# A change to a kernel

A Trainium2 kernel in raw Bass. Each change is traced through the code before it is run; then its result is given, and at the end why.

## The inputs

From the reference program:

~~~python
D_MODEL = 1024
BATCH = 1
SEQ = 512
DEPTH = 1
CHUNK = 64
N_META = 16
BLOCK = math.gcd(N_META, CHUNK)
N_MIXERS = 2
N_LAYERS_A = (DEPTH + N_MIXERS - 1) // N_MIXERS
N_LAYERS_B = DEPTH // N_MIXERS
EPS = 1e-6
D_FF = 2816
A_HEADS = 8
A_DK = D_MODEL // 2 // A_HEADS
A_DV = D_MODEL // A_HEADS
A_CONV = 4
A_QK = A_HEADS * A_DK
A_V = A_HEADS * A_DV
A_COLS = 2 * A_QK + 2 * A_V + 2 * A_HEADS
B_HEADS = 8
B_DK = 128
B_DV = D_MODEL // B_HEADS
B_F = B_HEADS * B_DK
B_I = B_HEADS * B_DV
B_COLS = 2 * B_F + 2 * B_I
MLA_HEADS = 8
Q_LORA_RANK = 256
KV_LORA_RANK = 128
QK_NOPE_DIM = 64
QK_ROPE_DIM = 32
V_HEAD_DIM = 64
MLA_SCALE = (QK_NOPE_DIM + QK_ROPE_DIM) ** -0.5
Q_BLOCK = 128
RET_HEADS = 8
RET_HEAD_DIM = 64
RET_CHUNK = 128
D_MIX = MLA_HEADS * V_HEAD_DIM + RET_HEADS * RET_HEAD_DIM
ROPE_THETA = 10000.0
D_IN = sum(IN_SIZES)
SPLIT_POINTS = tuple(int(s) for s in np.cumsum(IN_SIZES)[:-1])
_drawn_inputs = setup_inputs
def setup_inputs(seed=0):
    out = dict(first_inputs(seed))
    for name, value in second_inputs(seed + 1).items():
        if name != "x":
            out[name + "_2"] = value
    return out
def setup_inputs(seed=0):
    import zlib
    import numpy as np
    out = dict(_drawn_inputs(seed))
    spreads = {}
    factors = {'a_conv_b': 3.867,
     'ffn1_norm_2': 8.0,
     'mix_norm_2': 5.395,
     'q_norm_2': 8.0,
     'kv_norm_2': 8.0,
     'ffn2_norm_2': 23.261}
    for name, (base, spread) in spreads.items():
        noise = np.random.default_rng([zlib.crc32(name.encode()), seed]).standard_normal(out[name].shape)
        drawn = base * np.exp(spread * noise) if base else spread * noise
        out[name] = __import__('jax').numpy.asarray(drawn.astype(out[name].dtype))
    for name, factor in factors.items():
        out[name] = (out[name] * factor).astype(out[name].dtype)
    return out
~~~

## The kernel

This version passes the check below. Parts that the changes do not touch are left out, as marked.

~~~python
from contextlib import ExitStack
import numpy as np
import concourse.bass as bass
from concourse import mybir
F32 = mybir.dt.float32
F32R = mybir.dt.float32r
I32 = mybir.dt.int32
ACT = mybir.ActivationFunctionType
ALU = mybir.AluOpType
AX_X = mybir.AxisListType.X
P = 128
D = 1024
KD = D // P
META = 16
SEQ = 512
TOK = META + SEQ
# ... lines 17 to 21 left out
HEADS = 8
# ... lines 23 to 36 left out
NCONV = 4
HID_IN_XLO = 6
NFAST = KF - NCONV
# ... lines 40 to 42 left out
SPLIT = {1: 3, 2: 1}
# ... lines 44 to 62 left out
def constants():
# ... lines 64 to 70 left out
    def swap(name, rows, half):
        for m in rows:
            first = (m % (2 * half)) < half
            c[m + half if first else m - half, CONST[name].start + m] = -1.0 if first else 1.0
# ... lines 75 to 89 left out
def program(nc, dram, out, stop=99):
# ... lines 91 to 96 left out
    def region_parts(first, parts):
        with ExitStack() as r:
            common = {n: r.enter_context(nc.sbuf_tensor(n, s, dt)) for n, s, dt in first}
# ... lines 100 to 159 left out
    ps = ctx.enter_context(nc.psum_tensor("ps", [P, 8, 512], F32))
# ... lines 161 to 174 left out
    def bank(b, n, rows=P):
# ... lines 176 to 208 left out
    FFNS = [
        dict(gate=f_in[0], gc=0, up=f_in[0], uc=DFF, down=f_out[0], n=TOK, norm=("norm_gains", 0), post=8),
        dict(gate=f_in[1], gc=0, up=f_in[1], uc=DFF, down=f_out[1], n=SEQ, norm=("norm_gains", 32), post=40),
        dict(gate=dram["ffn1_w_gate_2"][0], gc=0, up=dram["ffn1_w_up_2"][0], uc=0, down=dram["ffn1_w_down_2"][0],
             n=SEQ, norm=("ffn1_norm_2", 0), post=None),
        dict(gate=dram["ffn2_w_gate_2"][0], gc=0, up=dram["ffn2_w_up_2"][0], uc=0, down=dram["ffn2_w_down_2"][0],
             n=SEQ, norm=("ffn2_norm_2", 0), post=None),
# ... lines 216 to 235 left out
    FAST = dict(mult=7, w_hi=7, kept=3, w_sum=4, w_lo_dve=3, w_lo_pool=4, A21=1, silu=1, c22=1, gate=1)
    FAST_AT = dict(M1=("mult", 1), M5=("mult", 2), M6=("mult", 4), M2=("mult", 5), M3=("mult", 6), M7=("mult", 7),
                   M4=("mult", 10), hi_A11=("w_hi", 1), hi_S1=("w_hi", 2), hi_S2=("w_hi", 4), hi_A12=("w_hi", 5),
                   hi_S4=("w_hi", 6), hi_S3=("w_hi", 7), hi_A22=("w_hi", 10), m1_kept=("kept", 1), m5_kept=("kept", 2),
                   u2_kept=("kept", 3), S1=("w_sum", 1), S2=("w_sum", 2), S4=("w_sum", 3), S3=("w_sum", 4),
                   lo_S1=("w_lo_dve", 1), lo_S2=("w_lo_dve", 2), lo_S4=("w_lo_dve", 3), lo_A11=("w_lo_pool", 1),
                   lo_A12=("w_lo_pool", 3), lo_S3=("w_lo_pool", 4), lo_A22=("w_lo_pool", 6), A21=("A21", 1),
                   silu=("silu", 1), c22=("c22", 1), gate=("gate", 1))
    norm_s, out_s = sems("norm", NORM), sems("out", OUTP)
    res_s = sems("res", ["t_ready", "h_ready"])
    ffn_s = sems("ffn", ["gate_scaled", "silu_done", "banks_free", "hid", "hid_hi", "hid_ready",
                         "x_ready", "x_diff", "x_hi", "x_lo"])
    fast_s = sems("fast", FAST)
    r_s = sems("rms", ["sums", "root", "recip", "spread", "ready"])
# ... lines 250 to 257 left out
    ffn_at = [dict(gate_scaled=NCONV * i, silu_done=NCONV * i, banks_free=(NCONV + 2) * i, hid=KF * i, hid_hi=KF * i,
                   hid_ready=KF * i, x_ready=2 * i, x_diff=4 * i, x_hi=7 * i, x_lo=7 * i)
# ... lines 260 to 265 left out
    r_at = [dict(sums=before_r[i], root=before_r[i], recip=before_r[i], spread=before_r[i],
                 ready=sum(2 if j in R_TOK else 0 if j in R_HALVED else 1 for j in range(i))) for i in range(10)]
    a1 = sems("mlstm", ["const", "z_ready", "conv_done", "qk_ready", "pad", "gates_read", "neg_abs", "softplus",
                        "rows_ready", "rows_exp", "v_ready", "rows_turned", "cols_ready", "bc_done", "E_ready", "E_masked",
                        "og_raw", "og_ready", "k_turned", "q_spread", "kd_ready", "qd_ready", "dots", "S_ready", "U_done",
                        "state_ready", "num_done", "den_ready", "scaled", "y_turned", "y_ready", "y_hi", "y_split"])
    a2 = sems("mix2", ["const", "pos", "decay", "raw_ready", "swapped", "swap_used", "roped", "angle", "trig",
                       "csq", "cstat", "croot", "cnorm", "chi", "csplit", "rg_ready", "rv_ready", "lg1", "lg2", "lg_ready",
                       "tables", "dec_exp", "dec_ready", "cent", "qf_ready", "qb_ready", "k_turned", "kd_ready", "dots",
                       "RS_ready", "U_done", "S_ready", "out_done", "csq2", "gated", "var", "rroot", "r_ready", "r_hi",
# ... lines 276 to 285 left out
    def load_ffn(sp, i):
# ... lines 287 to 291 left out
        for q in range(NCONV + 2):
            for g in range(2):
# ... lines 294 to 296 left out
                load(u, g, NFAST + q if q < NCONV else q - NCONV)
        for c in range(2, NFAST):
            u = u0 + 2 * (NCONV + c)
            sp.wait_ge(*done(i, "S3", (None, c - 2)))
# ... lines 301 to 305 left out
        for j, (m, q) in enumerate(DOWN_UNITS):
            piece = FFN_PIECES[q]
            if j == 0 or j == 2:
                sp.wait_ge(*done(i, "S3", (None, NFAST - 2 + j // 2)))
# ... lines 310 to 362 left out
    def pool_lo(pool, u0, u1):
        def lo(u, r=0):
            pool.wait_ge(hi_done, SLOTS * r + (u + 1))
            pool.tensor_tensor(wlo[:, u % SLOTS, :], raw[:, u % SLOTS, :], whi[:, u % SLOTS, :].bitcast(F32),
                               ALU.subtract).then_inc(lo_done, 1)
        whole = (u1 - u0) // SLOTS
        if whole > 0:
            with pool.Fori(0, whole) as r:
                for j in range(SLOTS):
                    lo(u0 + j, r)
        for u in range(u0 + whole * SLOTS, u1):
            lo(u)
# ... lines 375 to 378 left out
    def pool_res_half(pool, i, half, first, last):
        at = KD * half
        for k in range(first, last):
# ... lines 382 to 408 left out
    def pool_ffn(pool, i):
        f, s, n = FFNS[i], fast_s, FFNS[i]["n"]
        u0 = f["u0"]
        pool_lo(pool, u0 + (SLOTS if i in (1, 2) else AHEAD), u0 + 2 * NCONV)
        def lo(st, name, source, sem, by):
            pool.wait_ge(*done(i, "hi_" + name, st))
            pool.tensor_tensor(operand(wlo, i, name), source, operand(whi, i, name).bitcast(F32), ALU.subtract) \
                .then_inc(sem, by)
        def body(st):
            r, c = st
            nxt = (r, c + 1)
            lo(st, "S3", operand(stage, i, "S3"), s["w_lo_pool"], 1)
            more = r is not None or c + 1 < NFAST
            if more:
                lo(nxt, "A11", raw_blocks(i, c + 1)["A11"], s["w_lo_pool"], 1)
                lo(st, "A22", raw_blocks(i, c)["A22"], s["w_lo_pool"], 1)
                lo(nxt, "A12", raw_blocks(i, c + 1)["A12"], s["w_lo_pool"], 1)
            else:
                pool.wait_ge(hi_done, u0 + NU_UP)
                pool.tensor_tensor(operand(wlo, i, "A22"), raw_blocks(i, c)["A22"], operand(whi, i, "A22").bitcast(F32),
                                   ALU.subtract).then_inc(lo_done, 2 * NFAST)
        lo((None, 0), "A11", raw_blocks(i, 0)["A11"], s["w_lo_pool"], 1)
        lo((None, 0), "A12", raw_blocks(i, 0)["A12"], s["w_lo_pool"], 2)
# ... lines 432 to 469 left out
    def split_to(act, last):
        while cursor[0] <= min(last + AHEAD, UNITS - 1):
            split_hi(act, cursor[0])
            cursor[0] += 1
    def act_root(act, i):
        at, n = r_at[i], R_TOK.get(i, SEQ)
        c0 = 0 if n == TOK else 1
        act.wait_ge(r_s["sums"], at["sums"] + 1)
        act.activation(rcol[:, c0:], ps[:, 7, c0:CH + 1], ACT.Sqrt, scale=1.0 / D, bias=eps[:, :]) \
           .then_inc(r_s["root"], 1)
        if i == N6:
            return
        act.wait_ge(r_s["spread"], at["spread"] + 1)
        act.activation(rbc[:, META:TOK], ps[:, 6, :], ACT.Copy).then_inc(r_s["ready"], 1)
        if n == TOK:
            act.activation(rbc[:, 0:META], ps[:, 7, 16:16 + META], ACT.Copy).then_inc(r_s["ready"], 1)
    def act_root_half(act, i, half):
        act.wait_ge(r_s["sums"], r_at[i]["sums"] + half + 1)
        c = 1 + 2 * half
        act.activation(rcol[:, c:c + 2], ps[:, 7, c:c + 2], ACT.Sqrt, scale=1.0 / D, bias=eps[:, :]) \
           .then_inc(r_s["root"], 1)
# ... lines 491 to 498 left out
    def act_ffn(act, i):
        f, s, n = FFNS[i], fast_s, FFNS[i]["n"]
        c_s, c_at, u0 = ffn_s, ffn_at[i], f["u0"]
        h = half_of(n)
        def silu(q):
            b = q % 2
            act.wait_ge(c_s["gate_scaled"], c_at["gate_scaled"] + q + 1)
            act.activation(tile(wa, b, n), tile(wa, b, n), ACT.Silu).then_inc(c_s["silu_done"], 1)
        def x_hi(names, ready, wanted):
            for name, count_ in zip(names, wanted):
                act.wait_ge(ready, count_)
                act.activation(x_operand(xop, name, 0, n), x_operand(xop_f, name, 1, n), ACT.Copy) \
                   .then_inc(c_s["x_hi"], 1)
        def loaded(st, g):
            r, c = st
            u = u0 + 2 * (NCONV + c) + g
            wanted = loads_of(u)
            act.wait_ge(raw_loaded[u % SLOTS], wanted if r is None else r * 16 + wanted)
        def keep_a21(st):
            r, c = st
            loaded(st, 1)
            if r is None and c == 0:
                if n == TOK:
                    act.wait_ge(c_s["banks_free"], c_at["banks_free"] + NCONV + 2)
            else:
                act.wait_ge(*done(i, "S3", before(st)))
            act.activation(ps[:, 6, :], raw_blocks(i, c)["A21"], ACT.Copy).then_inc(s["A21"], 1)
        def hi(st, name, source, product):
            r, c = st
            if r is None and c == 0:
                act.wait_ge(unit_done, STARTED + u0 + 2 * NCONV - 4 + MULTS.index(name) // 2 + 1)
# ... lines 530 to 532 left out
            if name == "A22" and r is None and c == NFAST - 1:
                ins.then_inc(hi_done, 2 * NFAST)
            else:
                ins.then_inc(s["w_hi"], 2 if name == "S1" and r is None and c == 0 else 1)
        def hi_a11(st):
            loaded(st, 0)
            hi(st, "A11", raw_blocks(i, st[1])["A11"], "M1")
        def hi_sum(st, name, product):
            act.wait_ge(*done(i, name, st))
            hi(st, name, ps[:, 7, :] if name == "S1" else operand(stage, i, name), product)
        def keep(st, product, dst, bank_, free):
            act.wait_ge(*done(i, product, st))
            if free is not None:
                act.wait_ge(*free)
            act.activation(dst, ps[:, bank_, 0:h], ACT.Copy).then_inc(s["kept"], 1)
        def hid_hi(first, last):
            for at_ in range(first, last):
                k = HID_ORDER[at_]
                act.wait_ge(c_s["hid"], hid_made(i, k))
                act.wait_ge(*freed_by(i, at_ ))
                act.activation(hid_hi_tile(k, n), hid_tile(k, n), ACT.Copy).then_inc(c_s["hid_hi"], 1)
        def down_hi(j):
            u = u0 + NU_UP + j
            act.wait_ge(raw_loaded[u % SLOTS], loads_of(u))
            if j < 3:
                act.wait_ge(*done(i, ("M5", "M2", "M7")[j], (None, NFAST - 1)))
            else:
                act.wait_ge(unit_done, STARTED + u0 + NU_UP)
            act.activation(whi[:, u % SLOTS, :], raw[:, u % SLOTS, :], ACT.Copy).then_inc(hi_done, 1)
        def body(st):
            r, c = st
            nxt = (r, c + 1)
            first, last = r is None and c == 0, r is None and c == NFAST - 1
# ... lines 566 to 572 stand in the diff
            hi_sum(st, "S3", "M7")
            if not last:
                keep_a21(nxt)
                hi_a11(nxt)
            else:
                hid_hi(0, 3)
            keep(st, "M5", m5_of(n), d, None if first else done(i, "c22", before(st)))
            if not last:
                hi_sum(nxt, "S1", "M5")
            else:
                down_hi(0)
            hi(st, "A22", raw_blocks(i, c)["A22"], "M4")
            if last:
                hid_hi(3, 5)
            keep(st, "M6", kept(n)[:, 1, :], a, None)
            if not last:
                hi_sum(nxt, "S2", "M6")
                hi(nxt, "A12", raw_blocks(i, c + 1)["A12"], "M2")
            else:
                down_hi(1)
                hid_hi(5, 7)
            act.wait_ge(*done(i, "gate", st))
            act.activation(gates_of(n), gates_of(n), ACT.Silu).then_inc(s["silu"], 1)
        split_to_conv(act, u0, 1 if n == TOK else 3)
        silu(0)
# ... lines 598 to 605 stand in the diff
            hi_a11((None, 0))
            hi_sum((None, 0), "S1", "M5")
            hi_sum((None, 0), "S2", "M6")
            hi((None, 0), "A12", raw_blocks(i, 0)["A12"], "M2")
        if n == SEQ:
            prepare()
        silu(3)
        if n == TOK:
            prepare()
        body((None, 0))
        with act.Fori(0, NFAST // 2 - 1) as r:
            body((r, 1))
            body((r, 2))
        body((None, NFAST - 1))
        down_hi(2)
        hid_hi(7, 13)
        down_hi(3)
        hid_hi(13, KF)
        cursor[0] = u0 + NU_UP + AHEAD + 1
    def split_to_conv(act, u0, last):
        split_to(act, min(u0 + last, u0 + 2 * NCONV - 1 - AHEAD))
    def out_done(j, per):
        return 6 if per == 3 and j < 2 else per * (j + 1)
    def act_out_step(act, i, n, add, u0, per, norm, p):
        s, at = out_s, out_at[i]
        j, half = out_steps(i)[p]
        act.wait_ge(s["acc_done"], at["acc_done"] + p + (1 if p > KD else 2))
        if add:
# ... lines 634 to 642 left out
        if norm is not None:
            act.activation(tile(xhi, j, n), value, ACT.Copy, scale=gain(norm[1], j)).then_inc(norm_s["hi_ready"], 1)
    def act_out(act, i, n, add, u0, per, norm=None):
        split_to(act, u0 - 1)
        for p in range(KD):
# ... lines 648 to 652 left out
            act_out_step(act, i, n, add, u0, per, norm, p)
    def act_transition(act, i, u0, per, rms, norm, name, g0):
        s, u_next, res = norm_s, u0 + per * KD, res_at[i]["h_ready"]
        def x_hi(k, half):
            act.wait_ge(res_s["h_ready"], res + KD * half + k + 1)
            act.activation(half_tile(xhi, k, half), half_tile(hT, k, half), ACT.Copy, scale=gain(name, g0 + k)) \
               .then_inc(s["hi_ready"], 1)
        last = KD + SPLIT[i] - 1
        act_root_half(act, rms, 0)
# ... lines 662 to 665 left out
        x_hi(0, 0)
        x_hi(1, 0)
        act_out_step(act, i, SEQ, False, u0, per, None, last)
        x_hi(2, 0)
        x_hi(3, 0)
        act_root_half(act, rms, 1)
        x_hi(4, 0)
        split_to(act, u_next + 3 - AHEAD)
        for k in range(5, KD):
            x_hi(k, 0)
        for k in range(KD):
            x_hi(k, 1)
# ... lines 678 to 809 left out
    def act_deviation(act, m):
        act.wait_ge(a2["var"], m + 1)
        if m >= 1:
            act.wait_ge(a2["r_ready"], m)
# ... lines 814 to 816 left out
    def act_ret_hi(act, m):
        act.wait_ge(a2["r_ready"], m + 1)
# ... lines 819 to 882 left out
    def prog_scalar(act):
# ... lines 884 to 920 left out
        act_out(act, 3, SEQ, True, FFNS[2]["u0"] + NU_UP, 3, norm=(4, "mix_norm_2"))
# ... lines 922 to 941 left out
        act.wait_ge(r_s["recip"], r_at[N6]["recip"] + 1)
# ... lines 943 to 958 left out
    X_HI_ORDER = ["A11", "A12", "S4", "S1", "S3", "S2", "A22"]
    MULTS = ["A11", "S1", "S2", "A12", "S4", "S3", "A22"]
# ... lines 961 to 975 left out
    def raw_blocks(i, c):
        u = FFNS[i]["u0"] + 2 * (NCONV + c)
        g, w = raw[:, u % SLOTS, :], raw[:, (u + 1) % SLOTS, :]
        return dict(A11=g[:, 0:512], A12=g[:, 512:1024], A21=w[:, 0:512], A22=w[:, 512:1024])
# ... lines 980 to 984 left out
    def x_b12(n):
        o = x_offset("S2", 0)
        return xop_f[:, o:o + 4 * half_of(n)]
    def x_halves(k, n):
        h = half_of(n)
        first = x_offset("A11" if k < 4 else "A12", 1) + (k % 4) * h
        second = (x_offset("S2", 0) if k < 4 else x_offset("S4", 1)) + (k % 4) * h
        step = second - first
        return xop_f[:, first:first + 2 * step].rearrange("p (a n) -> p a n", a=2)[:, :, 0:h]
# ... lines 994 to 1012 left out
    def hid_made(i, k):
        return ffn_at[i]["hid"] + (k - NFAST + 1 if k >= NFAST else NCONV + k + 1)
# ... lines 1015 to 1019 left out
    def acc_banks(c, n):
        first = 3 * ((c + (n == SEQ)) % 2)
        return first, first + 1, first + 2
# ... lines 1023 to 1068 left out
    def dve_rms(v, i):
        s, at, n = r_s, r_at[i], R_TOK.get(i, SEQ)
# ... lines 1071 to 1073 left out
    def r_ready(v, i):
        v.wait_ge(r_s["ready"], r_at[i]["ready"] + (2 if i in R_TOK else 1))
# ... lines 1076 to 1079 left out
         .then_inc(norm_s["x_ready"], 1)
    def pair_squares(v, i, pairs):
        for k in range(0, 2 * pairs, 2):
            v.wait_ge(norm_s["sq_ready"], norm_at[i]["sq_ready"] + k + 2)
            ins = v.tensor_tensor(tile(sqbuf, k, SEQ), tile(sqbuf, k, SEQ), tile(sqbuf, k + 1, SEQ), ALU.add)
        ins.then_inc(norm_s["summed"], 1)
    def sum_square(v, i, k, n):
        def add(a, b, *needs):
            for count in needs:
                v.wait_ge(steps["dve"], count)
            step_count["dve"] += 1
            return v.tensor_tensor(tile(sqbuf, a, n), tile(sqbuf, a, n), tile(sqbuf, b, n), ALU.add) \
                    .then_inc(steps["dve"], 1)
        if k % 2 == 1:
            v.wait_ge(norm_s["sq_ready"], norm_at[i]["sq_ready"] + k + 1)
            add(k - 1, k)
        if k % 4 == 3:
            add(k - 3, k - 1, step_count["dve"])
        if k == KD - 1:
            v.wait_ge(steps["dve"], step_count["dve"])
            v.memset(cell[:, 0:1], 0.0).then_inc(norm_s["summed"], 1)
    def dve_norm(v, i, n, name, g0, squares=False):
        for k in range(KD):
            lo_of_x(v, i, k, n, name, g0)
            if squares:
                sum_square(v, i, k, n)
    def dve_ffn(v, i, rms, name, g0):
        f, s, n = FFNS[i], fast_s, FFNS[i]["n"]
# ... lines 1108 to 1120 stand in the diff
                v.wait_ge(c_s["hid"], c_at["hid"] + q - 1)
            v.tensor_tensor(tile(wb, b, n), tile(wa, b, n), bank(conv_bank(q, 1, n), n), ALU.mult) \
# ... lines 1123 to 1130 stand in the diff
                                             op0=ALU.mult, op1=ALU.mult)
                if k % 4 == 3:
                    ins.then_inc(c_s["x_ready"], 1)
        def differences():
            part = lambda name: x_operand(xop_f, name, 1, n)
            b12 = x_b12(n)
# ... lines 1137 to 1142 stand in the diff
            v.tensor_tensor(part("A22"), part("A12"), part("S2"), ALU.subtract).then_inc(c_s["x_diff"], 1)
        def x_lo(first, last):
            v.wait_ge(c_s["x_diff"], c_at["x_diff"] + 4)
            for name in MULTS[first:last]:
                v.wait_ge(c_s["x_hi"], c_at["x_hi"] + X_HI_ORDER.index(name) + 1)
                v.tensor_tensor(x_operand(xop, name, 1, n), x_operand(xop_f, name, 1, n),
                                x_operand(xop, name, 0, n).bitcast(F32), ALU.subtract).then_inc(c_s["x_lo"], 1)
        def first_use(st, name, product):
            r, c = st
            if r is None and c == 0:
                v.wait_ge(unit_done, STARTED + u0 + 2 * NCONV - 4 + MULTS.index(name) // 2 + 1)
            else:
                v.wait_ge(*done(i, product, before(st)))
        def s1(st):
            r, c = st
            v.wait_ge(*done(i, "A21", st))
            if not (r is None and c == 0):
                v.wait_ge(*done(i, "lo_S1", before(st)))
                v.wait_ge(*done(i, "S2", before(st)))
            elif n == TOK:
                v.wait_ge(c_s["banks_free"], c_at["banks_free"] + NCONV + 2)
            v.tensor_tensor(ps[:, 7, :], raw_blocks(i, c)["A22"], ps[:, 6, :], ALU.add).then_inc(s["w_sum"], 1)
        def s2(st):
            first_use(st, "S2", "M6")
            v.wait_ge(*done(i, "S1", st))
            v.tensor_tensor(operand(stage, i, "S2"), ps[:, 7, :], raw_blocks(i, st[1])["A11"], ALU.subtract) \
             .then_inc(s["w_sum"], 1)
        def s4(st):
            first_use(st, "S4", "M3")
            v.wait_ge(*done(i, "S2", st))
            v.tensor_tensor(operand(stage, i, "S4"), raw_blocks(i, st[1])["A12"], operand(stage, i, "S2"), ALU.subtract) \
             .then_inc(s["w_sum"], 1)
        def s3(st):
            first_use(st, "S3", "M7")
            v.tensor_tensor(operand(stage, i, "S3"), raw_blocks(i, st[1])["A11"], ps[:, 6, :], ALU.subtract) \
             .then_inc(s["w_sum"], 1)
        def lo(st, name):
            v.wait_ge(*done(i, "hi_" + name, st))
            if name == "S2":
                v.wait_ge(*done(i, "S4", st))
            v.tensor_tensor(operand(wlo, i, name), ps[:, 7, :] if name == "S1" else operand(stage, i, name),
                            operand(whi, i, name).bitcast(F32), ALU.subtract).then_inc(s["w_lo_dve"], 1)
        def corner(st):
# ... lines 1186 to 1189 left out
            if not (r is None and c == 0):
                v.wait_ge(c_s["hid"], count(c_at["hid"] + NCONV, st))
            v.tensor_tensor(c22_of(n), ps[:, a, 0:h], m5_of(n), ALU.add).then_inc(s["c22"], 1)
        def gate(st):
            r, c = st
            b = acc_banks(c, n)[1]
            v.wait_ge(*done(i, "M3", st))
            v.wait_ge(*done(i, "M2", st))
            v.wait_ge(*done(i, "u2_kept", st))
            v.wait_ge(c_s["hid"], count(c_at["hid"] + NCONV, st))
            v.tensor_tensor(gates_of(n), ps[:, b:b + 2, 0:h], kept(n), ALU.add).then_inc(s["gate"], 1)
        def hidden(st):
            r, c = st
            a = acc_banks(c, n)[0]
            if r is None and c == NFAST - 1:
                v.wait_ge(unit_done, STARTED + u0 + NU_UP)
            else:
                v.wait_ge(*done(i, "M4", st))
            v.wait_ge(*done(i, "silu", st))
            v.wait_ge(*done(i, "c22", st))
            v.tensor_tensor(hid_half(st, 0, n), ps[:, a, 0:h], gates_of(n)[:, 0, :], ALU.mult)
            v.tensor_tensor(hid_half(st, 1, n), c22_of(n), gates_of(n)[:, 1, :], ALU.mult).then_inc(c_s["hid"], 1)
        def hid_lo(first, last):
            for at_ in range(first, last):
                k = HID_ORDER[at_]
                v.wait_ge(c_s["hid_hi"], c_at["hid_hi"] + at_ + 1)
                if k < HID_IN_XLO:
                    v.wait_ge(*freed_by(i, KF + k))
                v.tensor_tensor(hid_lo_tile(k, n), hid_tile(k, n), hid_hi_tile(k, n).bitcast(F32), ALU.subtract) \
                 .then_inc(c_s["hid_ready"], 1)
        def body(st):
            r, c = st
            nxt, prev = (r, c + 1), (r, c - 1)
# ... lines 1223 to 1229 stand in the diff
                s1(nxt)
                lo(nxt, "S1")
            else:
                hid_lo(0, 1)
            if not first:
                hidden(prev)
            if not last:
                s2(nxt)
            else:
                hid_lo(1, 3)
# ... lines 1240 to 1268 stand in the diff
            body((r, 2))
        end = (None, NFAST - 1)
        body(end)
        corner(end)
        hid_lo(3, 10)
        hidden(end)
        hid_lo(10, KF)
        v.wait_ge(c_s["hid"], c_at["hid"] + KF)
    def free_ffn(v):
        v.memset(cell[:, 0:1], 0.0).then_inc(ffn_s["banks_free"], 2)
    def free_sums(v, n):
        v.memset(tile(sq, 1, n), 0.0).then_inc(out_s["acc_done"], 1)
        v.memset(tile(acc, 0, n), 0.0).then_inc(out_s["acc_done"], 1)
    def free_out(v, i, n):
        free_sums(v, n)
        v.memset(cell[:, 2:3], 0.0).then_inc(out_s["v_ready"], 2)
    def dve_out_step(v, i, n, value, u0, per, gains, add, norm, p):
        s, at = out_s, out_at[i]
        j, half = out_steps(i)[p]
        if p != KD:
            last_half = out_steps(i)[p - 1][1] if p > 0 else None
            if at["sq_ready"] + p > 0:
                v.wait_ge(s["sq_ready"], at["sq_ready"] + p)
            v.wait_ge(s["acc_done"], at["acc_done"] + p + (1 if p > KD else 2))
            a = part(acc, 0, n, last_half)
            v.tensor_tensor(a, a, part(sq, (j + 1) % 2, n, last_half), ALU.add).then_inc(s["acc_done"], 1)
        if add is None:
            v.wait_ge(s["sq_ready"], at["sq_ready"] + p + 1)
# ... lines 1297 to 1304 left out
        if norm is not None:
            v.wait_ge(norm_s["hi_ready"], norm_at[norm[0]]["hi_ready"] + j + 1)
            v.scalar_tensor_tensor(out=tile(xlo, j, n), in0=tile(value, j, n), scalar=gain(norm[1], j),
                                   in1=tile(xhi, j, n).bitcast(F32), op0=ALU.mult, op1=ALU.subtract) \
             .then_inc(norm_s["x_ready"], 1)
    def dve_out(v, i, n, value, u0, per, gains=None, add=None, norm=None):
        for p in range(KD):
            dve_out_step(v, i, n, value, u0, per, gains, add, norm, p)
    def dve_recips(v, i, half):
        c = 1 + 2 * half
        v.wait_ge(r_s["root"], r_at[i]["root"] + half + 1)
        v.reciprocal(rcol[:, c:c + 2], rcol[:, c:c + 2]).then_inc(r_s["recip"], 1)
    def dve_transition(v, i, value, u0, per, gains, rms, norm, name, g0):
        s, at = res_s, res_at[i]
        def scaled(k, half):
            if k == 0:
                v.wait_ge(r_s["spread"], r_at[rms]["spread"] + half + 1)
            if k >= 2:
                v.wait_ge(s["h_ready"], at["h_ready"] + KD * half + k - 1)
            v.tensor_tensor(half_tile(wa, k % 2, half), half_tile(value, k, half), ps[:, SPREAD_BANK[half], 0:HW], ALU.mult) \
             .then_inc(s["t_ready"], 1)
        def lo(k, half):
            v.wait_ge(norm_s["hi_ready"], norm_at[norm]["hi_ready"] + KD * half + k + 1)
            v.scalar_tensor_tensor(out=half_tile(xlo, k, half), in0=half_tile(hT, k, half), scalar=gain(name, g0 + k),
                                   in1=half_tile(xhi, k, half).bitcast(F32), op0=ALU.mult, op1=ALU.subtract) \
             .then_inc(norm_s["x_ready"], 1)
        def step(p):
            dve_out_step(v, i, SEQ, value, u0, per, gains, None, None, p)
        first = KD + SPLIT[i] - 1
        dve_recips(v, rms, 0)
        for half in range(2):
            scaled(0, half)
# ... lines 1337 to 1339 left out
            for k in range(1, KD + 2):
                if k < KD:
                    scaled(k, half)
                if half == 0 and SPLIT[i] == 3 and k in (2, 4):
                    step(KD + k // 2 - 1)
                if half == 0 and k == 5:
                    step(first)
                if half == 0 and k == 6:
                    dve_recips(v, rms, 1)
                if k >= 2:
                    lo(k - 2, half)
        pair_squares(v, norm, 3)
    def dve_res(v, i, n, value, rms, norm, name, g0):
        s, at = res_s, res_at[i]
        if n == TOK:
            r_ready(v, rms)
            r0 = tile(rbc, 0, n)
        else:
            v.wait_ge(r_s["spread"], r_at[rms]["spread"] + 1)
# ... lines 1359 to 1362 left out
        if n == SEQ:
            r_ready(v, rms)
        for k in range(1, KD + 2):
# ... lines 1366 to 1369 left out
            if k >= 2:
                lo_of_x(v, norm, k - 2, n, name, g0)
    def dve_mlstm(v):
# ... lines 1373 to 1378 left out
        r_ready(v, N1)
# ... lines 1380 to 1415 left out
        last = chunks(gb[:, META:TOK])[:, 0:CH - 1, P - 1:P].broadcast_to([HEADS, CH - 1, P])
        v.tensor_tensor(gw[:, 0:META], ga[:, 0:META], gb[:, META - 1:META].broadcast_to([HEADS, META]), ALU.add) \
         .then_inc(s["rows_ready"], 1)
        v.tensor_tensor(chunks(gw[:, META:TOK - P]), chunks(ga[:, META:TOK - P]), last, ALU.add) \
# ... lines 1420 to 1482 left out
        def normalize(p):
# ... lines 1484 to 1503 left out
            v.tensor_tensor(out[:, :, 0:CH - 1], num[:, :, :, 0:A_DV], r.broadcast_to([P, 2, CH - 1, A_DV]), ALU.mult)              .then_inc(s["scaled"], 1)
            for i in range(2):
                v.tensor_scalar(out[:, i, CH - 1], ps[:, 5 * i, 0:A_DV], dn[:, i, CH - 1:], None, ALU.mult)                  .then_inc(s["scaled"], 1)
# ... lines 1507 to 1513 left out
        def y_lo(h):
            hi, lo = y_part(h)
            v.wait_ge(s["y_hi"], h + 1)
            v.tensor_tensor(lo, tile(wb, h % 2, SEQ), hi.bitcast(F32), ALU.subtract).then_inc(s["y_split"], 1)
# ... lines 1518 to 1549 left out
    def dve_normed(v, m):
        ob = gated_tile(m)
        v.wait_ge(a2["rroot"], m + 1)
        v.tensor_tensor(ob, ob, tile(acc, 0, SEQ), ALU.mult).then_inc(a2["r_ready"], 1)
# ... lines 1554 to 1559 left out
    def dve_mix2(v):
# ... lines 1561 to 1569 left out
        def angles(j, co, si, first=0, last=8):
            ang, ab = m2[si][:, :], m2[co][:, :]
            if first == 0:
# ... lines 1573 to 1576 left out
            if last == 8:
# ... lines 1578 to 1583 left out
        def latent(k):
            x = m2["cq"][:, k, :] if k < 2 else m2["ckv"][:, :]
            hi = m2["cq_hi"][:, k, :] if k < 2 else m2["ckv_hi"][:, :]
            lo = m2["cq_lo"][:, k, :] if k < 2 else m2["ckv_lo"][:, :]
            return x, hi, lo
# ... lines 1589 to 1609 left out
        def latents(step):
# ... lines 1611 to 1617 left out
            else:
                for k in range(3):
                    x, hi, lo = latent(k)
                    v.wait_ge(s["chi"], k + 1)
                    v.tensor_tensor(lo, x, hi.bitcast(F32), ALU.subtract).then_inc(s["csplit"], 1)
        r_ready(v, N4)
# ... lines 1624 to 1807 left out
    def prog_vector(v):
# ... lines 1809 to 1825 left out
        dve_out(v, 0, TOK, ybuf, NU_UP, 3, gains=(8, 0.5))
# ... lines 1827 to 1844 left out
        dve_out(v, 3, SEQ, hT, FFNS[2]["u0"] + NU_UP, 3, add=0.5, norm=(4, "mix_norm_2"))
# ... lines 1846 to 1865 left out
    def product(pe, outs, lhs, rhs, first, last):
        n = 0
        for l, r in ((0, 0), (0, 1), (1, 0)):
            for o, x in zip(outs, rhs):
                ins = pe.matmul(o, lhs[l], x[r], start=first and n == 0, stop=last and n == 2)
# ... lines 1871 to 1876 left out
    def project(pe, b, n, u, norm=None, width=P, wn=P, before_last=None):
        for k in range(KD):
            if before_last is not None and k == KD - 1:
                before_last()
            if norm is not None:
                pe.wait_ge(norm_s["x_ready"], norm_at[norm]["x_ready"] + k + 1)
# ... lines 1883 to 1886 left out
    def column_sums(pe, sources, n):
# ... lines 1888 to 1892 left out
        ins.then_inc(r_s["sums"], 1)
# ... lines 1894 to 1897 left out
    def sum_half(pe, i, half):
        steps, c0 = KD + half * SPLIT[i], 2 * half
        last = (KD - 1) % 2 * TOK
        pe.wait_ge(out_s["acc_done"], out_at[i]["acc_done"] + KD + 2 + half * (SPLIT[i] - 1))
        pe.wait_ge(out_s["sq_ready"], out_at[i]["sq_ready"] + steps)
        for q, (buf, o) in enumerate(((acc, 0), (sq, last))):
# ... lines 1904 to 1906 left out
        ins.then_inc(r_s["sums"], 1)
    def spread_half(pe, rms, half):
        pe.wait_ge(r_s["recip"], r_at[rms]["recip"] + half + 1)
        for c in range(2):
            j = 2 * half + c + 1
            ins = pe.transpose(ps[:, SPREAD_BANK[half], c * P:(c + 1) * P], rcol[:, j:j + 1].broadcast_to([P, P]), ident[:, :])
        ins.then_inc(r_s["spread"], 1)
    def first_halves(pe, i, rms, norm, banks, units):
        at = norm_at[norm]["x_ready"]
        def multiply(b, u, k, half):
            pe.wait_ge(norm_s["x_ready"], at + KD * half + k + 1)
            w, x = w_tile(u, k), x_cols(k, META + HW * half, HW)
            for q, (l, r) in enumerate(((0, 0), (0, 1), (1, 0))):
                ins = pe.matmul(ps[:, b, HW * half:HW * (half + 1)], w[l], x[r], start=half == 0 and k == 0 and q == 0,
                                stop=k == KD - 1 and q == 2, skip_group_check=True)
            return ins
        for k in range(KD + LAG):
            for b, u, lag in zip(banks, units, (0, 0, LAG)):
                if k == lag:
                    pe.wait_ge(lo_done, u + 1)
                if lag <= k < KD + lag:
                    multiply(b, u, k - lag, 0)
            if k == 1:
                sum_half(pe, i, 1)
            if k == 3:
                spread_half(pe, rms, 1)
        for k in range(KD):
            for b, u in zip(banks, units):
# ... lines 1935 to 1940 stand in the diff
        else:
            pe.wait_ge(norm_s["sq_ready"], norm_at[i]["sq_ready"] + KD)
        for k in ((0, 2, 4), (6, 7))[part]:
            for c in range(CH):
                ins = pe.matmul(ps[:, 7, c + 1:c + 2], sqbuf[:, k * TOK + META + c * P:k * TOK + META + (c + 1) * P],
                                ones[:, 0:1], start=k == 0 and c == 0, stop=k == KD - 1, skip_group_check=True)
        if part == 1:
            ins.then_inc(r_s["sums"], 1)
    def sum_norm(pe, i, n):
        pe.wait_ge(norm_s["summed"], norm_at[i]["summed"] + 1)
        column_sums(pe, [(sqbuf, 0), (sqbuf, 4 * TOK)], n)
    def first_tiles(pe, norm, n, banks, units):
        for k in range(KD):
            pe.wait_ge(norm_s["x_ready"], norm_at[norm]["x_ready"] + k + 1)
            for b, u in zip(banks, units):
                if k == 0:
                    pe.wait_ge(lo_done, u + 1)
                p = pieces(b, n)
                ins = product(pe, [o for o, _, _ in p], w_tile(u, k), [x_cols(k, o, w) for _, o, w in p], k == 0, k == KD - 1)
                if k == KD - 1:
                    ins.then_inc(unit_done, 1)
    def spread(pe, rms):
        pe.wait_ge(r_s["recip"], r_at[rms]["recip"] + 1)
        if rms in R_TOK:
            pe.transpose(ps[:, 7, 16:16 + META], rcol[0:META, 0:1].broadcast_to([META, P]), ident[0:META, 0:META])
        for c in range(CH):
            ins = pe.transpose(ps[:, 6, c * P:(c + 1) * P], rcol[:, c + 1:c + 2].broadcast_to([P, P]), ident[:, :])
        ins.then_inc(r_s["spread"], 1)
    def pe_ffn(pe, i, norm, rms, acc_of=None):
        f, s, at, n, u0 = FFNS[i], ffn_s, ffn_at[i], FFNS[i]["n"], FFNS[i]["u0"]
        def unit(r, b, g, between=None):
            u = u0 + 2 * b + g
            pe.wait_ge(lo_done, r * 4 + (u + 1))
            pe.wait_ge(s["banks_free"], at["banks_free"] + conv_freed(2 * r + b, n))
            p = pieces(conv_bank(2 * r + b, g, n), n)
            for k in range(KD):
                if between is not None:
                    between(k)
                ins = product(pe, [o for o, _, _ in p], w_tile(u, k), [x_cols(k, o, w) for _, o, w in p],
                              k == 0, k == KD - 1)
            ins.then_inc(unit_done, 1)
        def operand(k):
            pe.wait_ge(norm_s["x_ready"], norm_at[norm]["x_ready"] + k + 1)
        def sums(k):
            if k == (1 if n == TOK else KD - 2):
                sum_norm(pe, norm, n)
            if n == TOK and k == KD - 3:
                spread(pe, rms)
        def spreading(k):
# ... lines 1990 to 1998 stand in the diff
            first_halves(pe, i, R1 if i == 1 else R2, norm, (0, 2, 1), (u0, u0 + 1, u0 + 2))
        elif acc_of is not None:
            sum_out(pe, acc_of, n)
            unit(0, 0, 0, operand)
            unit(0, 0, 1)
            unit(0, 1, 0, spreading)
        else:
            pe.wait_ge(s["banks_free"], at["banks_free"] + 1)
            first_tiles(pe, norm, n, (0, 4) if n == TOK else (0, 2), (u0, u0 + 1))
            unit(0, 1, 0, sums)
        if n == TOK:
            pe.wait_ge(r_s["ready"], r_at[rms]["ready"] + 2)
        unit(0, 1, 1, halved if norm in HALVED_NORM else spreading if acc_of is None else None)
        for q in range(2, NCONV):
            for g in range(2):
                unit(q // 2, q % 2, g)
        pe_fast(pe, i)
        u0 += NU_UP
        v_at = out_at[[0, 2, 3, 5][i]]["v_ready"]
        def tile_of(m, k, u):
            p = pieces(4 * (m % 2) if n == TOK else 4 + m % 2, n)
            hids = [hid_hi_tile(k, n), hid_lo_tile(k, n)]
            o0 = cols(n)[0]
            return product(pe, [o for o, _, _ in p], w_tile(u, k - min(FFN_PIECES[q])),
                           [[x[:, o - o0:o - o0 + w] for x in hids] for _, o, w in p], k == HID_ORDER[0], k == HID_ORDER[-1])
        def half_of_tile(half):
            pe.wait_ge(out_s["v_ready"], v_at + KD + half)
            for q, piece in enumerate(FFN_PIECES):
# ... lines 2027 to 2062 left out
    def pe_fast(pe, i):
        f, s, n = FFNS[i], fast_s, FFNS[i]["n"]
        c_s, c_at, h = ffn_s, ffn_at[i], half_of(n)
        def multiply(name, bank_, start):
            w = [operand(buf, i, name) for buf in (whi, wlo)]
            x = [x_operand(xop, name, low, n) for low in range(2)]
            pe.wait_ge(c_s["x_lo"], c_at["x_lo"] + MULTS.index(name) + 1)
# ... lines 2070 to 2074 left out
        def m4(st):
            r, c = st
            last = r is None and c == NFAST - 1
            if last:
# ... lines 2079 to 2082 left out
            ins = multiply("A22", acc_banks(c, n)[0], False)
            if last:
# ... lines 2085 to 2087 left out
        def body(st):
            r, c = st
            a, b, d = acc_banks(c, n)
            first = r is None and c == 0
            pe.wait_ge(*done(i, "lo_A11", st))
            if first:
                pe.wait_ge(c_s["banks_free"], c_at["banks_free"] + (NCONV + 1 if n == TOK else NCONV))
            elif r is None:
                pe.wait_ge(c_s["hid"], c_at["hid"] + NCONV + c - 1)
            else:
                pe.wait_ge(c_s["hid"], count(c_at["hid"] + NCONV - 1, st))
                if c == 1:
                    pe.wait_ge(c_s["banks_free"], c_at["banks_free"] + NCONV + 2)
            multiply("A11", a, True).then_inc(s["mult"], 1)
            pe.wait_ge(*done(i, "lo_S1", st))
            if first and n == TOK:
                pe.wait_ge(c_s["gate_scaled"], c_at["gate_scaled"] + NCONV)
            elif first:
                pe.wait_ge(c_s["banks_free"], c_at["banks_free"] + NCONV + 1)
            multiply("S1", d, True).then_inc(s["mult"], 2 if first else 1)
            if not first:
# ... lines 2109 to 2111 left out
            multiply("S2", a, False).then_inc(s["mult"], 1)
# ... lines 2113 to 2119 left out
            multiply("S3", a, False).then_inc(s["mult"], 1)
# ... lines 2121 to 2127 left out
    def pe_mlstm(pe):
        s, u0 = a1, U_M1
        first_tiles(pe, 1, TOK, (0, 2), (u0, u0 + 1))
        for m in range(2, 8):
            pe.wait_ge(lo_done, u0 + m + 1)
            if m == 3:
                spread(pe, N1)
# ... lines 2135 to 2140 left out
        pe.wait_ge(r_s["ready"], r_at[N1]["ready"] + 2)
# ... lines 2142 to 2200 left out
        def updates(p):
            pe.wait_ge(s["pad"], 3)
            pe.wait_ge(s["kd_ready"], 2 * (p + 1))
            if p >= 1:
                pe.wait_ge(s["scaled"], 3 * p)
# ... lines 2206 to 2224 left out
        def numerators(p):
            pe.wait_ge(s["S_ready"], 2 * (p + 1))
            pe.wait_ge(s["state_ready"], 4 * (p + 1))
            if p >= 1:
                pe.wait_ge(s["scaled"], 3 * p)
# ... lines 2230 to 2241 left out
        def turn(h):
            p, i = h // 2, h % 2
            pe.wait_ge(s["scaled"], 3 * (p + 1))
# ... lines 2245 to 2271 left out
        def out_units(first, last):
            for k in range(first, last):
# ... lines 2274 to 2307 left out
    def pe_mix2(pe):
# ... lines 2309 to 2320 left out
        for e in range(12):
# ... lines 2322 to 2328 left out
            if e == 1:
                spread(pe, N4)
# ... lines 2331 to 2444 left out
    def pe_mla(pe):
# ... lines 2446 to 2519 left out
        def spread_recips(g):
            pe.wait_ge(s["recip"], 2 * (g + 1))
            last = CH * (g + 1) - 1
            for pair in range(2):
                pe.wait_ge(s["PT_dve"], 3 * last + 2 + pair)
# ... lines 2525 to 2574 left out
    def prog_tensor(pe):
# ... lines 2576 to 2597 left out
        spread(pe, R0)
        pe.wait_ge(r_s["ready"], r_at[R0]["ready"] + 2)
# ... lines 2600 to 2650 left out
~~~

## The check

Each version is built for the chip and then run in the instruction-level simulator with its race detector on. The run must end, and the outputs must be finite and agree with the reference within bounds. A version can fail by a data race, a semaphore race, a deadlock, NaN or inf, wrong values, a read of memory that it has not written, or a refusal by the build. The simulator fills memory that was never written with NaN and refuses most reads of bytes that still belong to an earlier tile.

## Change 1, to the kernel above

~~~diff
--- before.py
+++ after.py
@@ -566,7 +566,7 @@
             a, b, d = acc_banks(c, n)
             hi_sum(st, "S4", "M3")
             if first:
-                free = (c_s["banks_free"], c_at["banks_free"] + NCONV + 2)
+                free = (c_s["banks_free"], c_at["banks_free"] + (NCONV + 2 if n == TOK else NCONV + 1))
             else:
                 free = done(i, "gate", before(st))
             keep(st, "M1", kept(n)[:, 0, :], a, free)
@@ -598,8 +598,12 @@
         split_to_conv(act, u0, 3)
         split_to_conv(act, u0, 5)
         x_hi(("A11", "A12", "S4"), c_s["x_ready"], [c_at["x_ready"] + q for q in (1, 2, 2)])
-        x_hi(("S1", "S3", "S2", "A22"), c_s["x_diff"], [c_at["x_diff"] + q for q in (1, 2, 3, 4)])
-        silu(1)
+        x_hi(("S1", "S3"), c_s["x_diff"], [c_at["x_diff"] + q for q in (1, 2)])
+        if n == SEQ:
+            silu(1)
+        x_hi(("S2", "A22"), c_s["x_diff"], [c_at["x_diff"] + q for q in (3, 4)])
+        if n == TOK:
+            silu(1)
         silu(2)
         def prepare():
             keep_a21((None, 0))
@@ -1108,13 +1112,14 @@
         c_s, c_at, u0 = ffn_s, ffn_at[i], f["u0"]
         h = half_of(n)
         o = cols(n)[0]
-        r_ready(v, rms)
-        def conv(q):
+        def conv_gate(q):
             b = q % 2
             v.wait_ge(unit_done, STARTED + u0 + 2 * q + 1)
             v.wait_ge(c_s["banks_free"], c_at["banks_free"] + q + 1)
             v.tensor_tensor(tile(wa, b, n), bank(conv_bank(q, 0, n), n), tile(rbc, 0, n), ALU.mult) \
              .then_inc(c_s["gate_scaled"], 1)
+        def conv_up(q):
+            b = q % 2
             v.wait_ge(c_s["silu_done"], c_at["silu_done"] + q + 1)
             v.wait_ge(unit_done, STARTED + u0 + 2 * q + 2)
             if q >= 2:
@@ -1123,8 +1128,11 @@
              .then_inc(c_s["banks_free"], 1)
             v.wait_ge(c_s["banks_free"], c_at["banks_free"] + q + 3)
             v.tensor_tensor(tile(hid_f, NFAST + q, n), tile(wb, b, n), tile(rbc, 0, n), ALU.mult).then_inc(c_s["hid"], 1)
-        def scaled():
-            for k in range(KD):
+        def conv(q):
+            conv_gate(q)
+            conv_up(q)
+        def scaled(first, last):
+            for k in range(first, last):
                 ins = v.scalar_tensor_tensor(out=x_halves(k, n), scalar=gain(name, g0 + k),
                                              in0=hT[:, k * TOK + o:(k + 1) * TOK].rearrange("p (a n) -> p a n", a=2),
                                              in1=(rbc[:, :] if n == TOK else ps[:, 6, :]).rearrange("p (a n) -> p a n", a=2),
@@ -1137,6 +1145,8 @@
             v.wait_ge(c_s["x_ready"], c_at["x_ready"] + 2)
             v.tensor_tensor(part("S1"), b12, part("A11"), ALU.subtract).then_inc(c_s["x_diff"], 1)
             v.tensor_tensor(part("S3"), part("S4"), b12, ALU.subtract).then_inc(c_s["x_diff"], 1)
+            if n == SEQ:
+                conv_gate(1)
             v.wait_ge(c_s["x_diff"], c_at["x_diff"] + 1)
             v.tensor_tensor(part("S2"), part("S4"), part("S1"), ALU.subtract).then_inc(c_s["x_diff"], 1)
             v.wait_ge(c_s["x_diff"], c_at["x_diff"] + 3)
@@ -1223,7 +1233,8 @@
             first, last = r is None and c == 0, r is None and c == NFAST - 1
             if not first:
                 corner(prev)
-            lo(st, "S2")
+            if not first or n == TOK:
+                lo(st, "S2")
             s3(st)
             lo(st, "S4")
             if not last:
@@ -1240,29 +1251,44 @@
             gate(st)
             if not last:
                 s4(nxt)
+        start = (None, 0)
         v.memset(cell[:, 2:3], 0.0).then_inc(out_s["v_ready"], 2)
         if n == TOK:
+            r_ready(v, rms)
             conv(0)
-        scaled()
-        if n == SEQ:
-            conv(0)
-        differences()
-        conv(1)
-        x_lo(0, 4)
-        conv(2)
-        start = (None, 0)
-        if n == SEQ:
-            s1(start)
-            x_lo(4, 5)
-            lo(start, "S1")
-            s2(start)
-        x_lo(5 if n == SEQ else 4, 7)
-        conv(3)
-        if n == TOK:
+            scaled(0, KD)
+            differences()
+            conv(1)
+            x_lo(0, 4)
+            conv(2)
+            x_lo(4, 7)
+            conv(3)
             s1(start)
             lo(start, "S1")
             s2(start)
-        s4(start)
+            s4(start)
+        else:
+            v.wait_ge(r_s["spread"], r_at[rms]["spread"] + 1)
+            scaled(0, 4)
+            r_ready(v, rms)
+            conv_gate(0)
+            scaled(4, KD)
+            conv_up(0)
+            differences()
+            conv_up(1)
+            x_lo(0, 2)
+            conv_gate(2)
+            x_lo(2, 4)
+            conv_up(2)
+            s1(start)
+            lo(start, "S1")
+            s2(start)
+            conv_gate(3)
+            x_lo(4, 5)
+            s4(start)
+            lo(start, "S2")
+            conv_up(3)
+            x_lo(5, 7)
         body(start)
         with v.Fori(0, NFAST // 2 - 1) as r:
             body((r, 1))
@@ -1935,6 +1961,8 @@
                 ins = multiply(b, u, k, 1)
                 if k == KD - 1:
                     ins.then_inc(unit_done, 1)
+            if k >= KD - 2:
+                sum_squares(pe, norm, k - KD + 2)
     def sum_squares(pe, i, part):
         if part == 0:
             pe.wait_ge(norm_s["summed"], norm_at[i]["summed"] + 1)
@@ -1990,9 +2018,7 @@
             if n == SEQ and k == 1:
                 spread(pe, rms)
         def halved(k):
-            if k in (1, 2):
-                sum_squares(pe, norm, k - 1)
-            if k == 6:
+            if k == 2:
                 spread(pe, rms)
         if norm in HALVED_NORM:
             pe.wait_ge(s["banks_free"], at["banks_free"])
~~~

### Trace

1. Hunks in order.
   - `act_ffn.body`: for SEQ, the first M1 keep waits `banks_free` at +5 instead of +6.
   - ACT prologue: for SEQ, `silu(1)` moves between x_hi S3 and x_hi S2.
   - `dve_ffn`: the leading `r_ready` goes. `conv` splits into `conv_gate` (wa, `gate_scaled`) and `conv_up` (wb, `banks_free`, `hid`), and `scaled` takes a range.
   - `differences`: SEQ runs `conv_gate(1)` after S3.
   - DVE `body`: the first SEQ body skips `lo S2`.
   - DVE prologue: SEQ gets a new order and waits `spread` before reading bank 6.
   - `first_halves`: `sum_squares` parts 0 and 1 run at k = 6 and 7 of the second loop (bank 7). `halved` keeps only `spread`, at k == 2.

2. `banks_free` by hand. One FFN owns NCONV+2 = 6 counts: 2 from `free_ffn`, 4 from `conv_up`. `conv_gate(q)` waits +q+1.
   - gate(0) waits 1 and gate(1) waits 2, both met by the 2.
   - gate(2) waits 3, so up(0) has read wa[0]. In the new order up(0) is earlier on the queue.
   - gate(3) waits 4, so up(1) has read wa[1]. up(1) is also earlier.
   - up(q) waits +q+3 after its own increment, which proves its wb write. up(2) waits hid +1 and up(3) waits hid +2, so the older wb reader is finished.

   The split keeps the wa and wb recycling intact.

3. Can ACT and DVE block each other?
   - DVE SEQ: scaled(0,4), gate0, scaled(4,8), up0, S1, S3, gate1, S2, A22, up1, x_lo 0-1, gate2, x_lo 2-3, up2, s1, lo S1, s2, gate3, x_lo 4, s4, lo S2, up3, x_lo 5-6.
   - ACT: silu0, hi A11 A12 S4 S1 S3, silu1, hi S2 A22, silu2, A21, A11, S1, S2, A12, silu3, body.
   - silu1 needs `gate_scaled` 2, and gate1 precedes the S2 difference. Gate1 needs unit u0+2 finished, which `first_halves` or `unit(0, 1, 0)` gives.
   - up1 needs silu1, which needs no later DVE work. x_lo(0,2) needs x_hi counts 1 and 4 and `x_diff` 4.
   - up2 needs silu2, after hi A22 (`x_diff` +4, already made). s1 needs ACT's A21, directly after silu2.
   - s2 feeds ACT hi_S2, which comes before silu3. lo S2 waits hi_S2, and up3 waits silu3, whose predecessors need s1 and s2 only.

   No cycle appears.

4. PE side of the same chain. The first multiply waits `banks_free` 4 (up1) and `x_lo` 1; S1 waits 5 (up2). Units 6 and 7 must finish before up3. `conv_freed` is left out, but gate3 still follows up2 as before. Units 4 and 5 feed gate2 and up2; up0 and up1 precede them.

5. Counts on shared semaphores. `w_sum` still goes S1, S2, S4, S3. `w_lo_dve` in SEQ goes lo_S1 = 1, lo_S2 = 2 in the prologue, then lo_S4 = 3 in the first body, where `if not first or n == TOK` removes the duplicate. In (r,1) and in the last body lo S2 runs as before. `x_lo` goes 0-2, 2-4, 4-5, 5-7, totalling 7. The ACT `x_hi` order still equals `X_HI_ORDER`. All totals per FFN are unchanged.

6. lo S2 and s4 earlier: are their slots free? `first_use` for S4 waits `unit_done` u0+8-4+4//2+1 = u0+7, and gate3 waits that too. lo S2 waits hi_S2, and that `hi` waited u0+6; it also waits S4. The same guards travel with the moved calls.

7. Bank 6 before `r_ready`. DVE now waits `spread` +1 and runs `scaled(0, 4)` reading `ps[:, 6, :]`. ACT may at that time run `act.activation(rbc[:, META:TOK], ps[:, 6, :], ACT.Copy)`. The data are complete, since the increment is on the last transpose. Is read against read a conflict? The Trainium skill's PSUM page says two engines reading one bank and quadrant together do collide on silicon. The check is the simulator's race detector. For SEQ, `dve_res` also waits `spread` and takes `r_ready` only later, with its reading lines left out. In `dve_transition`, `scaled` reads `SPREAD_BANK` straight from PSUM too. Two reads leave no order-dependent value, so a report here is possible but has little support.

8. Who next writes bank 6? ACT's `keep_a21` for (None, 0) in SEQ has no bank wait of its own. It follows x_hi A12 on ACT, which waited `x_ready` +2, set by k = 7 of `scaled`. ACT's own copy is behind `r_ready`, which DVE passes before k = 7 of `scaled`. rbc is first read in gate0, after `r_ready`. This write-after-read is ordered.

9. `xop_f` is written before `r_ready`. `spread` follows recip, root and sums, so earlier PE reads of sqbuf are past. `r_ready` added only the ACT copy, which touches bank 6 and rbc. The b12 area (hi slot of S2) is read by differences S1 and S3; ACT's hi S2 still waits `x_diff` +3.

10. `sum_squares` in `first_halves`. Part 0 (k = 6) waits `summed`, which `pair_squares` sends before `dve_ffn` begins, after all lo tiles. Part 1 (k = 7) waits `sq_ready` + 8. Bank 7 was last written by `sum_half(pe, i, 1)`. Its ACT read precedes recip, and `spread_half(pe, rms, 1)` has waited recip at k = 3 of the first loop. So `start` at k == 0 clears bits nobody still accumulates on. The x matmuls use banks 0, 2, 1. Could the squares need units u0 to u0+2? The square producer is left out. The printed DVE part needs none, and `split_to(act, u_next + 3 - AHEAD)` stops at u_next+3. `spread` at k == 2 still follows the sums. Nothing printed closes a loop.

11. M1 keep. Formerly `hi_sum(st, "S4", "M3")` came after s4, itself after conv(3), so all of conv was past. Now s4 precedes up3, and `banks_free` +5 proves only up2's first product. Is up2's second product, reading wb[0], past? S4's increment is later on the FIFO DVE queue than that product, and the Vector queue drains between operations, so wb[0] is finished. Still live are wa[1] and wb[1], used by up3. `kept(n)` is defined in left-out lines. If it lay in either of those, ACT would race up3; wa[0] or wb[0] is safe. No printed line puts it there.

12. M5 keep (no free wait) follows `hi_sum(st, "S3", "M7")`, whose s3 is in `body(start)` after up3. c22 and gates are DVE writes after up3. These remain ordered.

13. The memset on `v_ready` moves ahead of the SEQ wait. Its PE waits come after `pe_fast`, and earlier increments precede it on the same DVE queue, so no wait is met by the wrong count. TOK keeps its old order.

14. Weighing. Counts, cycles and slot guards close on printed lines. The riskiest new accesses are the M1 keep beside up3, where the S4 wait covers tile 0 and the place of `kept` is unseen, and the paired bank 6 reads. No printed line gives a fault, so a pass is forecast, with a data race as the main alternative.

Verdict before the run: it passes the check (chance of passing: 77 in 100).

### Result

The version failed with a data race.

~~~text
PsumBankConflict: PSUM bank conflict (core 0): Activation READ(ps) and the earlier DVE READ(ps) both use PSUM bank 6, partitions 0-31, and nothing orders them: the earlier instruction is DVE instruction #570 and engine Activation is only synchronized with DVE instructions through #565.
Prior Instruction I-4881 : DVE TensorScalarPtr out=[dt.float32@xop_f_set+1824:[[14784, 128], [3168, 2], [1, 256]]] in=[dt.float32@hT_set+1600:[[4224, 128], [1, 512]], dt.float32@vec_set+35:[[123, 128], [1, 1]], dt.float32@ps_set+3072:[[4096, 128], [1, 512]]] op0=AluOpType.mult reverse0=False op1=AluOpType.mult reverse1=False apply_transpose=False is_tensor_scalar_addr=False is_scalar_tensor_tensor=True is_tensor_tensor_scan=False negate_second_output=False  update:S[ffn_x_ready]++1
Current Instruction I-2196 : ACT Activation wait:S[rms_spread]>=6 out=[dt.float32@rbc_set+16:[[528, 128], [1, 512]]] in=[dt.float32@ps_set+3072:[[4096, 128], [1, 512]], 0, 1, 0] func=ActivationFunctionType.Copy  update:S[rms_ready]++1
~~~

## Trying a fix

Step 7 names this fault but discounts it: DVE #570 (I-4881, `x_ready` at k = 3 of `scaled(0, 4)`) and ACT's I-2196 both read bank 6 after `rms_spread`, unordered. Taking `r_ready` before the scaling orders them; ACT waiting on `x_ready` instead would risk a cycle.

~~~diff
--- before.py
+++ after.py
@@ -1269,7 +1269,6 @@
             s4(start)
         else:
-            v.wait_ge(r_s["spread"], r_at[rms]["spread"] + 1)
+            r_ready(v, rms)
             scaled(0, 4)
-            r_ready(v, rms)
             conv_gate(0)
             scaled(4, KD)
~~~

ACT's copy increments `ready` after its bank 6 read and itself waits `spread`, so DVE's reads now follow both the transposes and the copy. The kernel before the change had this order, so no new cycle is expected, and no count moves. The split convolutions and the other reorderings stay. The remaining risk is a second fault hidden until now, chiefly the M1 keep at `banks_free` +5 beside `conv_up(3)`, where `kept` is unseen. Chance of passing: 82 in 100.

The patched version passed the check.

The pass confirms that taking `r_ready` before `scaled(0, 4)` removes the reported conflict; the patched version was not run on a chip. It cures the fault, since the `ready` increment comes with ACT's copy itself. It gives up the overlap of the first four tiles with that copy; the other hunks stay. That waiting on `x_ready` "would risk a cycle" is a guess: the calls of `act_root` are left out.

## Why change 1 failed

The rule that decides the case is the check's: two engines may not touch one PSUM bank and quadrant unordered, even to read. Before the change the leading `r_ready(v, rms)` of `dve_ffn` kept the two readers apart. A chip would be exposed too (not run): the Trainium skill's PSUM page reports that overlapping ScalarE and VectorE reads raise `PSUM_COLLISION` and mostly return wrong data.

The trace in hindsight. The forecast before the first run was wrong, and step 7 is where it went wrong. It found the exact pair and recalled that such reads collide on silicon, then set that aside with "Two reads leave no order-dependent value". The measured collisions include read with read and corrupt the values returned. The result also shows that the check reports such a PSUM bank conflict as a data race, even between two reads.

Its comparison with `dve_transition` fails. There the printed lines of `act_root_half` read bank 7 and show no copy out of the spread bank, so no printed ACT read competes with DVE's read of `SPREAD_BANK`. For `dve_res` it drew support from lines it had not read.

Step 9 said `r_ready` added "only the ACT copy, which touches bank 6 and rbc", which was exactly the missing order.

Step 11 used the Vector drain as evidence that an earlier product was complete. The Trainium skill's VectorE page says the drain is no data-visibility fence. Its question about `kept` produced no reported fault: the patched version keeps that relaxed M1 wait and passed the check, which settles nothing about a chip.

Step 13 said "TOK keeps its old order", which is not so: the memset on `v_ready` now comes before `r_ready(v, rms)` for TOK as well. No fault was reported from it.

Step 14 said "No printed line gives a fault". The bank 6 copy in `act_root` and the bank 6 read in `scaled` are both printed, and after the change nothing printed orders one after the other.

To carry over. When a wait on a consumer's completion semaphore is replaced by a wait on the producer's, check whether that consumer is another engine still reading the same PSUM bank. Reads of one bank and quadrant by two different engines need an ordering too.
